# A change to a kernel

A Trainium2 kernel in raw Bass. Each change is traced through the code before it is run; then its result is given, and at the end why.

## The inputs

From the reference program:

~~~python
D_MODEL = 2048
BATCH = 1
SEQ = 256
DEPTH = 2
N_MIXERS = 2
HGRN_EXPAND = 128
HGRN_HEADS = D_MODEL // HGRN_EXPAND
HGRN_F_DIM = HGRN_HEADS * HGRN_EXPAND
HGRN_I_DIM = D_MODEL
HGRN_HEAD_I = HGRN_I_DIM // HGRN_HEADS
CHUNK = 64
CONV_WIDTH = 3
D_FF = 5632
EPS = 1e-6
N_HGRN = (DEPTH + 1) // 2
N_SC = DEPTH // 2
kernel_name = "hgrn2_shortconv_interleaved_trunk"
_drawn_inputs = setup_inputs
def setup_inputs(seed: int = 0) -> dict:
    key = jax.random.key(seed)
    ks = jax.random.split(key, 16)
    f32 = jnp.float32
    def w(k, shape, fan_in):
        return jax.random.normal(k, shape, f32) * (fan_in ** -0.5)
    def gain(k, shape):
        return 1.0 + 0.02 * jax.random.normal(k, shape, f32)
    return {
        "x": jax.random.normal(ks[0], (BATCH, SEQ, D_MODEL), f32),
        "norm_mix": gain(ks[1], (DEPTH, D_MODEL)),
        "norm_ffn": gain(ks[2], (DEPTH, D_MODEL)),
        "hgrn_w_in": w(ks[3], (N_HGRN, D_MODEL, 2 * HGRN_F_DIM + 2 * HGRN_I_DIM), D_MODEL),
        "hgrn_lb_table": 0.1 * jax.random.normal(ks[4], (DEPTH + 1, HGRN_F_DIM), f32),
        "hgrn_out_norm": gain(ks[5], (N_HGRN, HGRN_I_DIM)),
        "hgrn_w_out": w(ks[6], (N_HGRN, HGRN_I_DIM, D_MODEL), HGRN_I_DIM),
        "sc_w_in": w(ks[7], (N_SC, D_MODEL, 3 * D_MODEL), D_MODEL),
        "sc_conv": w(ks[8], (N_SC, CONV_WIDTH, D_MODEL), CONV_WIDTH),
        "sc_w_out": w(ks[9], (N_SC, D_MODEL, D_MODEL), D_MODEL),
        "ffn_w_up": w(ks[10], (DEPTH, D_MODEL, 2 * D_FF), D_MODEL),
        "ffn_conv": w(ks[11], (DEPTH, CONV_WIDTH, 2 * D_FF), CONV_WIDTH),
        "ffn_w_down": w(ks[12], (DEPTH, D_FF, D_MODEL), D_FF),
        "final_norm": gain(ks[13], (D_MODEL,)),
    }
def setup_inputs(seed=0):
    import zlib
    import numpy as np
    out = dict(_drawn_inputs(seed))
    spreads = {}
    factors = {'hgrn_lb_table': 7.612, 'hgrn_out_norm': 3.49, 'final_norm': 7.726, 'norm_ffn': 5.137}
    for name, (base, spread) in spreads.items():
        noise = np.random.default_rng([zlib.crc32(name.encode()), seed]).standard_normal(out[name].shape)
        drawn = base * np.exp(spread * noise) if base else spread * noise
        out[name] = __import__('jax').numpy.asarray(drawn.astype(out[name].dtype))
    for name, factor in factors.items():
        out[name] = (out[name] * factor).astype(out[name].dtype)
    return out
~~~

## The kernel

This version passes the check below. Parts that the changes do not touch are left out, as marked.

~~~python
from contextlib import ExitStack
import concourse.bass as bass
from concourse import mybir
F32 = mybir.dt.float32
F32R = mybir.dt.float32r
U8 = mybir.dt.uint8
ALU = mybir.AluOpType
ACT = mybir.ActivationFunctionType
P = 128
D = 2048
T = 256
FF = 5632
TAPS = 3
EPS = 1e-6
DT = D // P
FT = FF // P
HEADS = 16
TG = 4
# ... lines 19 to 23 left out
RING = 4
STAGES = 2
SETS = 2
RUN = 2
LEVELS = [1, 2, 4, 8, 16, 32, 64, 128]
HALF = P // 2
MASKS = (2 + len(LEVELS) - 1) * P
NORM_MIX, NORM_FFN, LB, OUT_NORM = 0, 2 * DT, 4 * DT, 7 * DT
# ... lines 32 to 35 left out
class Phase:
    def __init__(self, before, n, groups, k_tiles, scales=0, corrects=True, parts=2):
        self.n, self.groups, self.cpg, self.parts = n, groups, k_tiles // KC, parts
        self.cpi, self.api = groups * self.cpg, groups * parts
        self.scales, self.corrections = scales, self.api if corrects else 0
        self.c0 = before.c0 + before.n * before.cpi if before else 0
        self.a0 = before.a0 + before.n * before.api if before else 0
        self.scaled0 = before.scaled0 + before.n * before.scales if before else 0
        self.corr0 = before.corr0 + before.n * before.corrections if before else 0
        assert self.cpi % RING == 0 and self.c0 % RING == 0 and self.api % SETS == 0
# ... lines 46 to 57 stand in the diff
DOWN0 = Phase(UP0, 2, 2, FT, corrects=False)
SC_IN = Phase(DOWN0, 2, 6, DT, scales=6)
SC_OUT = Phase(SC_IN, 2, 2, DT, corrects=False)
UP1 = Phase(SC_OUT, 11, 2, DT, scales=2)
DOWN1 = Phase(UP1, 2, 2, FT, corrects=False, parts=1)
CHUNKS = DOWN1.c0 + DOWN1.n * DOWN1.cpi
# ... lines 64 to 67 left out
BOUND_AT = 1
SQUARES_AT = [1, 3, 4, 5]
SQUARES_BY = [4, 8, 16, 24, 32]
S_RS_HGRN = 0
WARM = 16
# ... lines 73 to 79 stand in the diff
RS_AT = 6
LATE_RS_AT = 8
S_RS_OUT = S_HGRN + HGRN_STAGES * HGRN_IN.n
S_RS_UP0, S_RS_SC, S_RS_UP1, S_H = (S_RS_OUT + n for n in (1, 2, 3, 4))
TURN_H_AT = [6, 9, 12, 15]
def loop(e, phase, body, peel_last=False):
    body(0, True)
    end = phase.n - peel_last
    if end > 2:
        with e.Fori(1, end) as i:
            body(i, False)
    elif end == 2:
# ... lines 92 to 94 left out
def trunk(nc, x, parameters, hgrn_w_in, hgrn_w_out, sc_w_in, sc_w_out, ffn_w_up, ffn_w_down, final_norm, identity,
          level_masks, out):
    with ExitStack() as ctx:
        def sb(name, shape, dt=F32):
            return ctx.enter_context(nc.sbuf_tensor(name, shape, dt))
        def sem(name):
            return ctx.enter_context(nc.semaphore(name))
# ... lines 102 to 105 left out
        def scratch(name, shape, dt=F32):
            return scratch_at.enter_context(nc.sbuf_tensor(name, shape, dt))
        fpre = scratch("fpre", [P, TG, T])
        suf = scratch("suf", [P, TG, T])
        qh = scratch("qh", [P, TG, T])
        kh = scratch("kh", [P, TG, T])
        ql = scratch("ql", [P, 2, TG, P])
        kl = scratch("kl", [P, 2, TG, P])
# ... lines 114 to 120 stand in the diff
        act_high = sb("act_high", [P, FT - DT, 2, T], F32R)
        h = sb("h", [P, DT, T])
        h_tok = scratch("h_tok", [P, T // P, D])
        final_w = scratch("final_w", [P, D])
        scratch_at.close()
        xn = sb("xn", [P, DT, 2, T], F32R)
        raw = sb("raw", [P, RING, KW, GW])
        w_parts = sb("w_parts", [P, RING, KW, 2, GW], F32R)
        corr = sb("corr", [P, TW, T])
        pad = sb("pad", [P, TG, T + TAPS - 1])
        ta = sb("ta", [P, TG, T])
        tb = sb("tb", [P, TG, T])
        sq_acc = sb("sq_acc", [P, 2, T])
# ... lines 134 to 146 left out
        side = ctx.enter_context(nc.psum_tensor("side", [P, STAGES, TG * T], F32))
        w_loaded = [sem(f"w_loaded{n}") for n in range(RING)]
# ... lines 149 to 155 left out
        hi_used = sem("hi_used")
        lo_used = sem("lo_used")
        acc_free = sem("acc_free")
        corr_ready = sem("corr_ready")
# ... lines 160 to 165 stand in the diff
        once_chain = sem("once_chain")
        lb_max_ready = sem("lb_max_ready")
        lb_exp_ready = sem("lb_exp_ready")
        h_ready = sem("h_ready")
        sq_ready = sem("sq_ready")
        sq_sum = sem("sq_sum")
# ... lines 172 to 175 left out
        act_ready = sem("act_ready")
        var_ready = sem("var_ready")
        std_ready = sem("std_ready")
        gate_sig = sem("gate_sig")
# ... lines 180 to 196 left out
        def at(i, per, first):
            return i * per + first
# ... lines 199 to 207 left out
        def _(sp):
            def stream(phase, w, column):
                def body(i, first):
                    for g in range(phase.groups):
                        for kk, (part, k, _, _) in enumerate(phase.steps(first, g)):
# ... lines 213 to 218 left out
                            sp.sem_inc(loads_begun, 1)
                            sp.dma_start(raw_slot(phase, c), rows_of(phase, w, k, part, column(i, g))) \
                                .then_inc(w_loaded[c % RING], 16)
# ... lines 222 to 243 left out
        def _(pool):
            for t in (ones, sq_acc, pad):
                nc.gpsimd.memset(t[:], 1.0 if t is ones else 0.0).then_inc(inits, 1)
            nc.gpsimd.memset(a_diag[:], 0.0).then_inc(inits, 1)
        @block.scalar
        def _(act_e):
            act_e.dma_start(par[:, 0:SC_CONV], parameters[:, 0:SC_CONV]).then_inc(par_loaded, 16)
            def split(i, phase, c):
                act_e.wait_ge(w_loaded[c % RING], at(i, 4 * phase.cpi, 16 * (c // RING + 1)))
                act_e.wait_ge(hi_used, at(i, phase.cpi, c + 1))
                nc.scalar.activation(w_parts[:, c % RING, :, 0, :], raw[:, c % RING], ACT.Copy).then_inc(hi_ready, 1)
            def correction(i, phase, g, part, c):
                done = hi_used if phase is HGRN_IN and g == V_GROUP else lo_used
                act_e.wait_ge(done, at(i, phase.cpi, c + 1 + RING))
                a = g * phase.parts + part
                act_e.wait_ge(acc_free, at(i, phase.api, phase.a0 + a + SETS))
# ... lines 260 to 266 left out
            def phase_of(phase, pieces, peel_last=False):
                def body(i, first):
                    for g in range(phase.groups):
                        for kk, (part, _, _, ends) in enumerate(phase.steps(first, g)):
                            c = phase.c0 + g * phase.cpg + kk
                            last = isinstance(i, int) and i * phase.cpi + c + RING >= CHUNKS
                            if not last:
                                split(i, phase, c + RING)
                            if ends and phase.corrections:
                                correction(i, phase, g, part, c)
                            pieces(i, first, g, kk)
                loop(act_e, phase, body, peel_last)
            def input_high_parts(g):
                act_e.wait_ge(x_loaded[g], 16)
                for part in range(TG // TW):
                    high_parts(g * TG + part * TW, NORM_MIX, TW).then_inc(input_hi_ready, 1)
            def root(n, width=T):
                act_e.wait_ge(var_ready, n + 1)
# ... lines 285 to 290 left out
            def residual(i, r, part, tile, weight):
                act_e.wait_ge(h_ready, at(i, 4, r + part + 1))
                high_parts(tile + part * TW, weight, TW).then_inc(xhi_ready, 1)
                nc.scalar.activation(ta[:, part * TW:(part + 1) * TW, :], h[:, bass.ds(tile + part * TW, TW), :],
                                     ACT.Square).then_inc(sq_ready, 1)
            def residual_phase(phase, r0, weight, rs_n=None, carry=None):
                def pieces(i, first, g, kk):
                    if carry and first:
                        carry(g, kk)
                    if rs_n is not None and first and (g, kk) == (0, RS_AT):
                        root(rs_n)
                    part, _, _, ends = phase.steps(first, g)[kk]
                    tile = i * (2 * TG) + g * TG
                    if rs_n is not None and kk == phase.cpg - 1:
                        for part in range(phase.parts):
                            residual(i, r0 + g * phase.parts, part, tile, weight)
                    elif rs_n is None and ends:
                        residual(i, r0 + g * phase.parts, part, tile, weight)
                phase_of(phase, pieces)
            def up_phase(phase, n, rs_n):
                def pieces(i, first, g, kk):
                    if first and (g, kk) == (0, RS_AT):
                        root(rs_n)
                    if (g, kk) == (1, 2):
                        act_e.wait_ge(conv_ready, at(i, 1, n + 1))
                        nc.scalar.activation(ta[:], ta[:], ACT.Silu).then_inc(silu_ready, 1)
                phase_of(phase, pieces)
            act_e.wait_ge(inits, 1)
            nc.scalar.activation(std[:, 0:1], ones[:, 0:1], ACT.Copy)
            act_e.wait_ge(par_loaded, 16)
            for c in range(RING):
                if c in X_BEFORE_SPLIT:
                    input_high_parts(X_BEFORE_SPLIT[c])
                split(0, HGRN_IN, c)
                if c == BOUND_AT:
                    act_e.wait_ge(lb_max_ready, 1)
                    nc.scalar.activation(lb_exp[:], lb_exp[:], ACT.Exp).then_inc(lb_exp_ready, 1)
            def output_steps(i, g, kk):
# ... lines 329 to 337 stand in the diff
                if first and g == 0 and kk in SQUARES_AT:
                    n = SQUARES_AT.index(kk)
                    if n >= 2:
                        act_e.wait_ge(sq_sum, n - 1)
                    nc.scalar.activation([ta, tb][n % 2][:], h[:, n * TG:(n + 1) * TG, :], ACT.Square) \
                        .then_inc(sq_ready, 1)
                if first and (g, kk) == (0, HGRN_IN.cpg - 1):
                    root(0, T + 2)
                if first and g == 1 and kk % 2 == 1:
                    tiles = slice(kk // 2 * TG, (kk // 2 + 1) * TG)
                    act_e.wait_ge(xn_ready, (kk // 2 + 1) * 2)
                    nc.scalar.activation(x_mirror[:, tiles], mirrored(xn[:, tiles, :, P:].bitcast(F32)), ACT.Copy) \
                        .then_inc(mirror_ready, 1)
                if (g, kk) in ((1, 0), (2, 0)):
                    act_e.wait_ge(scaled_ready, at(i, HGRN_IN.scales, g))
                    nc.scalar.activation(tb[:], ta[:], ACT.Sigmoid).then_inc(gate_sig, 1)
                if not first:
                    output_steps(i - 1, g, kk)
            phase_of(HGRN_IN, hgrn)
            residual_phase(HGRN_OUT, 0, NORM_FFN, rs_n=1, carry=lambda g, kk: output_steps(HGRN_IN.n - 1, g, kk))
            up_phase(UP0, 0, 2)
            residual_phase(DOWN0, 8, NORM_MIX + DT)
# ... lines 360 to 365 left out
            def final(i, first, g, kk):
                if first and (g, kk) == (0, 0):
                    act_e.wait_ge(lo_used, DOWN1.c0 + RING)
                    act_e.dma_start(final_w[:], final_norm.partition_broadcast(P)).then_inc(final_w_loaded, 16)
# ... lines 370 to 376 left out
            def squares(n, b):
                act_e.wait_ge(sum_ready, n * (T // P) + b + 1)
# ... lines 379 to 381 left out
            def finish(b):
                act_e.wait_ge(var_ready, 6 + b)
                nc.scalar.activation(std[:, b:b + 1], std[:, b:b + 1], ACT.Sqrt).then_inc(std_ready, 1)
                act_e.wait_ge(y_ready, 2 * (T // P))
                act_e.wait_ge(y_scale, b + 1)
                y = y_tok[:, b, 0:2 * GC]
                nc.scalar.activation(y, y, ACT.Copy, scale=rs[:, b:b + 1]).then_inc(y_scaled, 1)
                act_e.wait_ge(y_scaled, b + 1)
                act_e.dma_start(out[0].rearrange("(b p) n -> p b n", p=P)[:, b, 0:2 * GC], y).then_inc(y_stored, 16)
            phase_of(DOWN1, final, peel_last=True)
        @block.vector
        def _(dve):
            v = nc.vector
            links = [0, 0, 0]
            def link(ins, i):
                links[2] += 1
                ins.then_inc(chain, 1)
                dve.wait_ge(chain, at(i, links[1], links[0] + links[2]))
            def mark(ins):
                links[2] += 1
                return ins.then_inc(chain, 1)
            def await_mark(i):
                dve.wait_ge(chain, at(i, links[1], links[0] + links[2]))
            def phase_of(phase, pieces, peel_last=False, ahead=None, into=None):
                def body(i, first):
                    links[2] = 0
                    for g in range(phase.groups):
                        for kk, (part, _, _, ends) in enumerate(phase.steps(first, g)):
# ... lines 410 to 416 stand in the diff
                            if not last:
                                split(i, phase, c + RING)
                            if ends and phase.corrections and not early:
                                corrected(i, phase, g, part, into(g))
                            pieces(i, first, g, kk)
                    if first:
                        links[1] = links[2]
                    assert links[1] == links[2]
                links[1] = 0
                loop(dve, phase, body, peel_last)
                links[0] += phase.n * links[1]
                links[1] = links[2] = 0
            def split(i, phase, c):
                dve.wait_ge(hi_ready, at(i, phase.cpi, c + 1))
                dve.wait_ge(lo_used, at(i, phase.cpi, c + 1))
                v.tensor_tensor(w_parts[:, c % RING, :, 1, :], raw[:, c % RING],
                                w_parts[:, c % RING, :, 0, :].bitcast(F32), ALU.subtract).then_inc(lo_ready, 1)
            once_steps = [0]
            def then(ins):
                once_steps[0] += 1
                ins.then_inc(once_chain, 1)
                dve.wait_ge(once_chain, once_steps[0])
            def rms(n, stage, width=T):
                dve.wait_ge(stage_done, stage + 1)
# ... lines 441 to 444 left out
                v.sem_inc(stage_free, 1)
# ... lines 446 to 468 left out
            def add_squares(i, per, n, sums, src):
                dve.wait_ge(sq_ready, at(i, per, n + 1))
                dve.wait_ge(sq_sum, at(i, per, sums))
                v.tensor_tensor(sq_acc[:], sq_acc[:], src, ALU.add).then_inc(sq_sum, 1)
            def low_parts(tile, weight, n=TG):
                for j in range(n):
                    o = v.scalar_tensor_tensor(out=xn[:, bass.ds(tile + j, 1), 1, :], in0=h[:, bass.ds(tile + j, 1), :],
                                               scalar=par[:, bass.ds(weight + tile + j, 1)],
                                               in1=xn[:, bass.ds(tile + j, 1), 0, :].bitcast(F32),
                                               op0=ALU.mult, op1=ALU.subtract)
                o.then_inc(xn_ready, 1)
            def split_act(i, tile, src):
                dst = act[:, bass.ds(tile, TG), :, :]
                link(v.tensor_copy(dst[:, :, 0, :], src), i)
                v.tensor_tensor(dst[:, :, 1, :], src, dst[:, :, 0, :].bitcast(F32), ALU.subtract).then_inc(act_ready, 1)
            late = [0, 0]
            carried = []
            def convolve(link, dst, column, step, tiles=range(TG)):
                for tap in reversed(range(TAPS)):
                    for j in tiles:
                        w = par[:, bass.ds(column + tap * step + j, 1)]
                        src = pad[:, j, tap:tap + T]
                        if tap == TAPS - 1:
                            o = v.tensor_scalar(dst[:, j, :], src, w, None, ALU.mult)
                        else:
                            o = v.scalar_tensor_tensor(out=dst[:, j, :], in0=src, scalar=w, in1=dst[:, j, :],
                                                       op0=ALU.mult, op1=ALU.add)
                    if tap:
                        link(o)
                return o
            def normed(i, phase, r, sq, part, tile, weight):
# ... lines 500 to 506 stand in the diff
                        carry(g, kk)
                    if rs_n is not None and first and (g, kk) == (0, RS_AT):
                        rms(rs_n, rs_stage)
                    part, _, _, ends = phase.steps(first, g)[kk]
                    tile = i * (2 * TG) + g * TG
                    r, sq = (n0 + g * phase.parts for n0 in (r0, sq0))
                    if rs_n is not None and kk == phase.cpg - 1:
                        await_corrected(i, phase, g)
                        link(v.tensor_tensor(tb[:], tb[:], rs[:, None, 0:T].to_broadcast([P, TG, T]), ALU.mult), i)
                        for part in range(phase.parts):
                            dst = h[:, bass.ds(tile + part * TW, TW), :]
                            v.tensor_tensor(dst, dst, tb[:, part * TW:(part + 1) * TW, :], ALU.add).then_inc(h_ready, 1)
                        for part in range(phase.parts):
                            dve.wait_ge(h_ready, at(i, 4, r + part + 1))
                            normed(i, phase, r, sq, part, tile, weight)
                    elif rs_n is None and ends:
                        a = g * phase.parts + part
                        c = phase.c0 + g * phase.cpg + kk
                        dst = h[:, bass.ds(tile + part * TW, TW), :]
                        dve.wait_ge(lo_used, at(i, phase.cpi, c + 1 + RING))
                        link(v.tensor_tensor(dst, dst, acc[:, a % SETS, :, 0:T], ALU.add), i)
                        v.tensor_tensor(dst, dst, acc[:, a % SETS, :, T:], ALU.add).then_inc(h_ready, 1)
# ... lines 529 to 535 stand in the diff
                def late_steps(i, g, kk):
                    def late_link(ins):
                        late[1] += 1
                        ins.then_inc(late_chain, 1)
                        dve.wait_ge(late_chain, at(i, late_links, late_base + late[1]))
                    if g or kk > 4:
                        return
                    if kk == 0:
                        late[1] = 0
                        await_scaled(i, phase, 1)
                        convolve(late_link, tb, conv + FT + i * TG, 2 * FT, (0, 1))
                    elif kk == 1:
                        late_link(convolve(late_link, tb, conv + FT + i * TG, 2 * FT, (2, 3)))
                    elif kk == 2:
                        dve.wait_ge(silu_ready, at(i, 1, n + 1))
                        late_link(v.tensor_tensor(tb[:], ta[:], tb[:], ALU.mult))
                    elif kk == 3:
                        late_link(v.tensor_copy(act[:, bass.ds(i * TG, TG), 0, :], tb[:]))
                    else:
                        dst = act[:, bass.ds(i * TG, TG), :, :]
                        v.tensor_tensor(dst[:, :, 1, :], tb[:], dst[:, :, 0, :].bitcast(F32), ALU.subtract) \
                            .then_inc(act_ready, 1)
                        assert late[1] == late_links
                def pieces(i, first, g, kk):
# ... lines 560 to 568 left out
                    if (g, kk) == (1, 1):
                        convolve(lambda ins: link(ins, i), ta, conv + i * TG, 2 * FT, (2, 3)).then_inc(conv_ready, 1)
# ... lines 571 to 586 left out
            v.sem_inc(lo_ready, RING)
            v.sem_inc(acc_free, SETS)
            v.sem_inc(stage_free, STAGES)
# ... lines 590 to 607 left out
            def level_operands(i, m):
# ... lines 609 to 613 left out
                v.tensor_tensor(q_to, halves(qh[:], n)[:, :, 1], pre[:, :, 1], ALU.mult)
                if n == P:
                    v.tensor_tensor(kl[:, buf], kh[:, :, 0:P], suf[:, :, 0:P], ALU.mult).then_inc(qk_ready, 1)
                    return
                k_to = kl[:, buf].rearrange("p j (w z n) -> p j w z n", z=2, n=n)
                for b in range(T // P):
                    if n == 1:
                        o = v.tensor_copy(k_to[:, :, :, b], keys(kh, b, n))
                    else:
                        o = v.tensor_tensor(k_to[:, :, :, b], keys(kh, b, n), keys(suf, b, n), ALU.mult)
# ... lines 624 to 627 left out
                else:
                    dve.wait_ge(qk_ready, at(i, 1 + len(LEVELS), m + 2))
                    shape = [P, TG * T // (2 * n), n]
                    mark(v.tensor_tensor(su[:, :, 0], su[:, :, 0], pre[:, :, 1, n - 1:n].to_broadcast(shape),
                                         ALU.mult))
            def prefixes(i, m):
                n = LEVELS[m]
                pre = halves(fpre[:], n)
                shape = [P, TG * T // (2 * n), n]
                await_mark(i)
# ... lines 638 to 650 stand in the diff
                elif LEVELS[m] < P:
                    n = LEVELS[m]
                    at_mask = T + m * P
                    mask = masks[:, at_mask:at_mask + P].rearrange("p (w n) -> p w n", n=n)
                    o = v.copy_predicated(
                        a_diag[:].rearrange("p j b (w z n) -> p j (b w) z n", z=2, n=n)[:, :, :, 1],
                        mask[:, None].to_broadcast([P, TG, P // n, n]),
                        src[:, 0:TG * P].rearrange("p (j w n) -> p j w n", j=TG, n=n))
# ... lines 659 to 695 stand in the diff
                        dve.wait_ge(stage_free, at(i, HGRN_STAGES, S_HGRN + stage + 1 + STAGES))
            def hgrn(i, first, g, kk):
                n = g * HGRN_IN.cpg + kk - 2 * HGRN_IN.cpg
                if first and (g, kk) == (0, X_LATE_AT):
                    input_low_parts(X_LATE)
                if first and g == 0 and kk in SQUARES_AT:
                    n_sq = SQUARES_AT.index(kk)
                    dve.wait_ge(sq_ready, n_sq + 1)
                    src = [ta, tb][n_sq % 2]
                    then(v.tensor_tensor(sq_acc[:], sq_acc[:], src[:, 0:2, :], ALU.add))
                    then(v.tensor_tensor(sq_acc[:], sq_acc[:], src[:, 2:4, :], ALU.add))
                    if n_sq == DT // TG - 1:
                        then(v.tensor_copy(sq_mirror[:], mirrored(sq_acc[:, :, P:])))
# ... lines 709 to 717 stand in the diff
                    dve.wait_ge(inits, 4)
                    dve.wait_ge(masks_loaded, 16)
                    dve.wait_ge(conv_par_loaded, 16)
                if (g, kk) == (1, 0):
                    dve.wait_ge(gate_sig, at(i, 3, 1))
                    for j in range(TG):
                        c = bass.ds(i * TG + j, 1)
                        o = v.tensor_scalar(fpre[:, j, :], tb[:, j, :], one_less_lb[:, c], lb[:, c], ALU.mult, ALU.add)
# ... lines 726 to 748 stand in the diff
                if first and (g, kk) == (0, RS_AT):
                    rms(3, S_RS_SC)
                tile = i * (2 * TG) + (g // 3) * TG
                if g % 3 == 2 and kk == 0:
                    link(convolve(lambda ins: link(ins, i), tb, SC_CONV + tile, DT), i)
                if kk != last:
                    return
                if g % 3 == 0:
                    scaled(i, SC_IN, g, g, ta[:])
                elif g % 3 == 1:
# ... lines 759 to 761 left out
                    link(v.tensor_tensor(u, u, ta[:], ALU.mult), i)
                else:
                    scaled(i, SC_IN, g, g, ta[:])
                    await_scaled(i, SC_IN, g)
                    link(v.tensor_tensor(tb[:], ta[:], tb[:], ALU.mult), i)
                    split_act(i, tile, tb[:])
            phase_of(SC_IN, sc, into=lambda g: pad[:, :, TAPS - 1:] if g % 3 == 1 else ta)
            residual_phase(SC_OUT, 16, 24, NORM_FFN + DT)
            up_phase(UP1, UP0.n, 4, S_RS_UP1, FFN_CONV + TAPS * 2 * FT)
            carry = carried.pop()
            def final(i, first, g, kk):
# ... lines 773 to 776 left out
                if first and g == 0 and kk - 1 in TURN_H_AT:
                    m = TURN_H_AT.index(kk - 1)
                    dve.wait_ge(stage_done, S_H + m + 1)
# ... lines 780 to 783 left out
                    v.sem_inc(stage_free, 1)
# ... lines 785 to 795 left out
                dve.wait_ge(hi_used, DOWN1.c0 + (n + 1) * DOWN1.cpg + RING)
# ... lines 797 to 800 left out
                for b in range(T // P):
                    dve.wait_ge(sum_ready, n * (T // P) + b + 1)
                    if b == T // P - 1:
                        v.sem_inc(acc_free, 1)
# ... lines 805 to 809 left out
            def finish(n, g, b, cols):
                if b == 0:
                    dve.wait_ge(first_block_done, 1)
                else:
                    dve.wait_ge(hi_used, CHUNKS + RING)
                add_down(g, b, cols)
                dve.wait_ge(sq_tok_ready, n * (T // P) + b + 1)
                v.scalar_tensor_tensor(out=std[:, b:b + 1], in0=sq_tok[:, n, b:b + 1], scalar=1.0 / D,
                                       in1=sq_part[:, b:b + 1], op0=ALU.mult, op1=ALU.add).then_inc(var_ready, 1)
# ... lines 819 to 824 left out
                v.scalar_tensor_tensor(out=y_tok[:, b, cols], in0=h_tok[:, b, cols], scalar=rs[:, b:b + 1],
                                       in1=final_w[:, cols], op0=ALU.mult, op1=ALU.mult).then_inc(y_tok_ready, 1)
            phase_of(DOWN1, final, True)
        @block.tensor
        def _(pe):
            mm = nc.tensor.matmul
            def stage(s, steps, i=0, per=0):
                pe.wait_ge(stage_free, at(i, per, s + 1))
                for step in steps:
                    o = step(side[:, s % STAGES])
                o.then_inc(stage_done, 1)
# ... lines 836 to 842 left out
            def sum_squares(n, s, tokens_too=False):
                pe.wait_ge(sq_sum, SQUARES_BY[n])
# ... lines 845 to 877 left out
            def wide_tokens(to, c, src, k, begin, end, blocks=range(T // P)):
                w = w_parts[:, c % RING]
                for q in range(KC):
                    t = k * KC + q
                    hi, lo = (w[:, 2 * q:2 * q + 2, n, :] for n in range(2))
                    for b in blocks:
# ... lines 884 to 887 left out
                        high = mm(bank, x_lo, hi, start=False, stop=end and q == KC - 1)
                return low, high
            def last_chunks(to, c0, src, steps):
                for b in range(T // P):
                    for n, (_, k, begin, end) in enumerate(steps):
                        if b == 0:
                            pe.wait_ge(hi_ready, c0 + n + 1)
                            pe.wait_ge(lo_ready, c0 + n + 1 + RING)
                        low, high = wide_tokens(to, c0 + n, src, k, begin, end, [b])
# ... lines 897 to 899 left out
                        elif end:
                            high.then_inc(first_block_done, 1)
            def phase_of(phase, src, ready, ready0, per=1, rs=None, pieces=None, carry=None, rs_at=(0, RS_AT)):
                def between(i, first, g, kk):
                    if carry and first:
                        carry(g, kk)
                    if first and rs and (g, kk) == rs_at:
                        sum_squares(*rs)
                    if pieces:
                        pieces(i, first, g, kk)
                def body(i, first):
# ... lines 911 to 921 stand in the diff
                                if begin:
                                    pe.wait_ge(acc_free, at(i, phase.api, phase.a0 + a + 1))
                                need = k + 1 if phase.parts == 2 else k * KC // TG + 1
                                if first and g == 0 and need > seen:
# ... lines 926 to 929 left out
                                if phase is DOWN1:
                                    pe.wait_ge(lo_ready, at(i, phase.cpi, c + 1 + RING))
                                    low, high = wide_tokens(to, c, src, k, begin, end)
                                    low.then_inc(lo_used, 1)
                                    high.then_inc(hi_used, 1)
                                elif phase is HGRN_IN and g == V_GROUP:
                                    if first and part == 0:
                                        pe.wait_ge(mirror_ready, k + 1)
                                    pe.wait_ge(lo_ready, at(i, phase.cpi, c + 1 + RING))
                                    token_boths(to, c, src, k, begin)
                                else:
# ... lines 941 to 949 stand in the diff
                                    token_highs(to, c, src, k, end)
# ... lines 951 to 957 stand in the diff
            pe.sem_inc(hi_used, RING)
            pe.sem_inc(lo_used, RING)
            pe.wait_ge(inits, 1)
# ... lines 961 to 967 stand in the diff
                steps = []
                for j in range(TG):
                    for b, a, col, begin, end in ((0, a_diag[:, j, 0], 0, j % 2 == 0, True),
                                                  (0, a_off[:, j], P, False, False),
                                                  (1, a_diag[:, j, 1], P, False, True)):
                        steps.append(lambda to, j=j, b=b, a=a, col=col, begin=begin, end=end: mm(
                            to[:, j * T + col:j * T + col + P], vt[:, j, b], a, start=begin, stop=end,
                            skip_group_check=True))
                stage(S_HGRN + HGRN_STAGES - 1, steps, i, HGRN_STAGES)
            def hgrn(i, first, g, kk):
                if not first:
                    output(i - 1, g, kk)
                n = g * HGRN_IN.cpg + kk - 2 * HGRN_IN.cpg
                for s, (after, what, m) in enumerate(PLAN):
                    if n != after or what == OUTPUT:
                        continue
                    if what == LEVEL:
                        pe.wait_ge(qk_ready, at(i, 1 + len(LEVELS), m + 2))
                        if m < 0:
                            steps = [lambda to, j=j, b=b: mm(to[:, (2 * j + b) * P:(2 * j + b + 1) * P],
                                                             kl[:, 1, j] if b else kh[:, j, 0:P], qh[:, j, b * P:(b + 1) * P],
# ... lines 989 to 1012 left out
def kernel(**inputs):
# ... lines 1014 to 1027 left out
    args = [nc.dram_tensor(k, a.shape, mybir.dt.from_np(a.dtype), kind="ExternalInput").ap() for k, a in arrays.items()]
    args.append(nc.dram_tensor("out", (1, T, D), F32, kind="ExternalOutput").ap())
    trunk(nc, *args)
    return run_bass_kernel_spmd(nc, [arrays], core_ids=[0]).results[0]["out"]
~~~

## The check

Each version is built for the chip and then run in the instruction-level simulator with its race detector on. The run must end, and the outputs must be finite and agree with the reference within bounds. A version can fail by a data race, a semaphore race, a deadlock, NaN or inf, wrong values, a read of memory that it has not written, or a refusal by the build. The simulator fills memory that was never written with NaN and refuses most reads of bytes that still belong to an earlier tile. The race detector takes semaphore waits and drains, with what follows from them, as order. Queue order serves between TensorE's matmuls and transposes, except in the row-tile case below; on another engine it does not order a compute instruction's write after an earlier compute instruction's read, whatever the distance. It also counts as data races, when nothing orders them, two engines on one PSUM bank and 32-partition quadrant, reads included; two matmuls from different row tiles of one tiling mode into one bank and quadrant; and two Pool instructions in which different Q7 cores both read or both write the same 16 partitions, the cores being counted from each operand's start partition. A wait on an engine's compute instruction covers its earlier compute instructions. Most reads of SBUF or PSUM bytes last written under another tensor's name are refused, padding included.

## Change 1, to the kernel above

~~~diff
--- before.py
+++ after.py
@@ -46,12 +46,18 @@
     def steps(self, first, g):
         if self.parts == 1:
             order = [(0, k) for k in range(self.cpg)]
+        elif first and g == 0 and self is HGRN_OUT:
+            order = [(0, 0), (0, 1), (1, 0), (1, 1), (0, 2), (1, 2), (0, 3), (1, 3)]
         elif first and g == 0 and self.cpg == 8:
             order = [(0, 0), (0, 1), (1, 0), (0, 2), (1, 1), (0, 3), (1, 2), (1, 3)]
         else:
             order = [(part, k) for part in range(2) for k in range(self.cpg // 2)]
         last = self.cpg // self.parts - 1
         return [(part, k, k == 0, k == last) for part, k in order]
+    def runs(self, first, g, end):
+        single = self is DOWN1 or self is HGRN_IN and first and g == 0
+        paired = 0 if single else self.cpg - RUN if self is HGRN_OUT and first and g == 0 else end
+        return [range(k, k + RUN) for k in range(0, paired, RUN)] + [range(k, k + 1) for k in range(paired, end)]
 HGRN_IN = Phase(None, 4, 4, DT, scales=3)
 HGRN_OUT = Phase(HGRN_IN, 2, 2, DT)
 UP0 = Phase(HGRN_OUT, 11, 2, DT, scales=2)
@@ -73,7 +79,7 @@
 S_HGRN = S_RS_HGRN + 1
 LEVEL, OUTPUT = range(2)
 PLAN = [(2, LEVEL, -1), (3, LEVEL, 0), (5, LEVEL, 1), (6, LEVEL, 2), (8, LEVEL, 3), (10, LEVEL, 4),
-        (12, LEVEL, 5), (13, LEVEL, 6), (15, LEVEL, 7), (18, OUTPUT, 0)]
+        (12, LEVEL, 5), (13, LEVEL, 6), (15, LEVEL, 7), (17, OUTPUT, 0)]
 V_GROUP = 2
 LEAD = 2
 HGRN_STAGES = len(PLAN)
@@ -114,7 +120,6 @@
         vt = scratch("vt", [P, TG, 2, P])
         a_diag = scratch("a_diag", [P, TG, 2, P])
         a_off = scratch("a_off", [P, TG, P])
-        o_sb = scratch("o_sb", [P, TG, T])
         x_mirror = scratch("x_mirror", [P, DT, 2, P], F32R)
         sq_mirror = scratch("sq_mirror", [P, 2, P])
         scratch_at.close()
@@ -160,6 +165,7 @@
         scaled_ready = sem("scaled_ready")
         stage_done = sem("stage_done")
         stage_free = sem("stage_free")
+        stage_seen = sem("stage_seen")
         inits = sem("inits")
         chain = sem("chain")
         late_chain = sem("late_chain")
@@ -329,9 +335,11 @@
                 if (g, kk) == (0, 0):
                     act_e.wait_ge(scaled_ready, at(i, HGRN_IN.scales, 3))
                     nc.scalar.activation(tb[:], ta[:], ACT.Sigmoid).then_inc(gate_sig, 1)
-                if (g, kk) == (0, 3):
-                    act_e.wait_ge(stage_free, at(i, HGRN_STAGES, S_HGRN + HGRN_STAGES + STAGES))
-                    nc.scalar.activation(qh[:], o_sb[:], ACT.Square).then_inc(sq_ready, 1)
+                if (g, kk) == (0, 2):
+                    s = S_HGRN + HGRN_STAGES - 1
+                    act_e.wait_ge(stage_done, at(i, HGRN_STAGES, s + 1))
+                    nc.scalar.activation(qh[:], side[:, s % STAGES].rearrange("p (j t) -> p j t", j=TG), ACT.Square) \
+                        .then_inc(sq_ready, 1)
             def hgrn(i, first, g, kk):
                 if first and (g, kk) == (0, X_LATE_AT):
                     input_high_parts(X_LATE)
@@ -410,7 +418,7 @@
                             c = phase.c0 + g * phase.cpg + kk
                             last = isinstance(i, int) and i * phase.cpi + c + RING >= CHUNKS
                             if ahead:
-                                ahead(i, g, kk)
+                                ahead(i, first, g, kk)
                             early = first and phase is HGRN_IN and g == 0
                             if early and ends:
                                 corrected(i, phase, g, part, into(g))
@@ -500,7 +508,7 @@
                 dve.wait_ge(xhi_ready, at(i, 4, r + part + 1))
                 low_parts(tile + part * TW, weight, TW)
                 add_squares(i, 4, sq + part, sq + part, ta[:, part * TW:(part + 1) * TW, :])
-            def residual_phase(phase, r0, sq0, weight, rs_n=None, rs_stage=None):
+            def residual_phase(phase, r0, sq0, weight, rs_n=None, rs_stage=None, ahead=None):
                 carry = carried.pop() if carried else None
                 def pieces(i, first, g, kk):
                     if carry and first:
@@ -529,7 +537,7 @@
                         dve.wait_ge(h_ready, at(i, 4, r + part + 1))
                         v.sem_inc(acc_free, 1)
                         normed(i, phase, r, sq, part, tile, weight)
-                phase_of(phase, pieces, into=lambda g: tb)
+                phase_of(phase, pieces, ahead=ahead, into=lambda g: tb)
             def up_phase(phase, n, rs_n, rs_stage, conv):
                 late_links = 7
                 late_base = late[0]
@@ -638,13 +646,9 @@
                 mark(v.tensor_tensor(pre[:, :, 1], pre[:, :, 1], pre[:, :, 0, n - 1:n].to_broadcast(shape), ALU.mult))
             def take_stage(i, stage):
                 s = S_HGRN + stage
-                _, what, m = PLAN[stage]
+                _, _, m = PLAN[stage]
                 src = side[:, s % STAGES]
-                if what == OUTPUT:
-                    dve.wait_ge(stage_done, at(i, HGRN_STAGES, s + 1))
-                if what == OUTPUT:
-                    o = v.tensor_copy(o_sb[:], src.rearrange("p (j t) -> p j t", j=TG))
-                elif m < 0:
+                if m < 0:
                     mask = masks[:, None, 0:T].to_broadcast([P, TG, T])
                     o = v.copy_predicated(a_diag[:].rearrange("p j b t -> p j (b t)"), mask,
                                           src.rearrange("p (j t) -> p j t", j=TG))
@@ -659,37 +663,43 @@
                 else:
                     o = v.tensor_copy(a_off[:], src[:, 0:TG * P].rearrange("p (j t) -> p j t", j=TG))
                 o.then_inc(stage_free, 1)
+            late_links = 4
+            def late_link(i, ins):
+                late[1] += 1
+                ins.then_inc(late_chain, 1)
+                dve.wait_ge(late_chain, at(i, late_links, late[1]))
             def output_steps(i, g, kk):
-                late_links = 4
-                def late_link(ins):
-                    late[1] += 1
-                    ins.then_inc(late_chain, 1)
-                    dve.wait_ge(late_chain, at(i, late_links, late[1]))
                 if g:
                     return
                 if kk == 0:
                     late[1] = 0
+                    dve.wait_ge(stage_done, at(i, HGRN_STAGES, S_HGRN + HGRN_STAGES - 1))
+                    v.sem_inc(stage_seen, 1)
                     take_stage(i, HGRN_STAGES - 2)
+                if kk == 1:
+                    dve.wait_ge(gate_sig, at(i, 3, 3))
+                    late_link(i, v.tensor_tensor(tb[:], ta[:], tb[:], ALU.mult))
                 if kk == 2:
-                    dve.wait_ge(gate_sig, at(i, 3, 3))
-                    late_link(v.tensor_tensor(tb[:], ta[:], tb[:], ALU.mult))
-                    take_stage(i, HGRN_STAGES - 1)
-                    dve.wait_ge(stage_free, at(i, HGRN_STAGES, S_HGRN + HGRN_STAGES + STAGES))
+                    s = S_HGRN + HGRN_STAGES - 1
+                    o_t = side[:, s % STAGES].rearrange("p (j t) -> p j t", j=TG)
+                    dve.wait_ge(stage_done, at(i, HGRN_STAGES, s + 1))
                     for j in range(TG):
-                        o = v.scalar_tensor_tensor(out=tb[:, j, :], in0=o_sb[:, j, :],
+                        o = v.scalar_tensor_tensor(out=tb[:, j, :], in0=o_t[:, j, :],
                                                    scalar=par[:, bass.ds(OUT_NORM + i * TG + j, 1)], in1=tb[:, j, :],
                                                    op0=ALU.mult, op1=ALU.mult)
-                    late_link(o)
-                if kk == 3:
-                    late_link(v.tensor_copy(act[:, bass.ds(i * TG, TG), 0, :], tb[:]))
+                    late_link(i, o)
+                    late_link(i, v.tensor_copy(act[:, bass.ds(i * TG, TG), 0, :], tb[:]))
                     dst = act[:, bass.ds(i * TG, TG), :, :]
                     v.tensor_tensor(dst[:, :, 1, :], tb[:], dst[:, :, 0, :].bitcast(F32), ALU.subtract) \
                         .then_inc(act_ready, 1)
-                if kk == 4:
-                    dve.wait_ge(sq_ready, at(i, 1, 4 + 1))
-                    late_link(v.tensor_tensor(sq_acc[:], sq_acc[:], qh[:, 0:2, :], ALU.add))
-                    v.tensor_tensor(sq_acc[:], sq_acc[:], qh[:, 2:4, :], ALU.add).then_inc(sq_sum, 1)
-                    assert late[1] == late_links
+            def output_sums(i, g, kk):
+                if (g, kk) != (0, 4):
+                    return
+                dve.wait_ge(sq_ready, at(i, 1, 4 + 1))
+                v.sem_inc(stage_free, 1)
+                late_link(i, v.tensor_tensor(sq_acc[:], sq_acc[:], qh[:, 0:2, :], ALU.add))
+                v.tensor_tensor(sq_acc[:], sq_acc[:], qh[:, 2:4, :], ALU.add).then_inc(sq_sum, 1)
+                assert late[1] == late_links
             def last_take(i, g, kk):
                 for stage, (after, what, _) in enumerate(PLAN):
                     if what == LEVEL and g * HGRN_IN.cpg + kk - 2 * HGRN_IN.cpg == after + 2:
@@ -709,9 +719,6 @@
                     v.sem_inc(sq_sum, 1)
                 if first and (g, kk) == (0, last):
                     rms(0, S_RS_HGRN, T + 2)
-                for stage, (after, _, _) in enumerate(PLAN):
-                    if n == after + 1:
-                        take_stage(i, stage)
                 if kk == last and g != V_GROUP:
                     scaled(i, HGRN_IN, g, min(g, V_GROUP), ta[:])
                 if first and (g, kk) == (1, 0):
@@ -726,23 +733,37 @@
                     link(o, i)
                     v.tensor_scalar(kh[:], fpre[:], -1.0, 1.0, ALU.mult, ALU.add)
                     v.tensor_scalar(kl[:, 1], mirrored(fpre[:, :, P:]), -1.0, 1.0, ALU.mult, ALU.add)
-                for after, what, m in PLAN:
-                    if what == LEVEL and 0 <= m < len(LEVELS) - 1 and n == after - LEAD + 1:
-                        prefixes(i, m)
                 if not first:
-                    output_steps(i - 1, g, kk)
+                    output_sums(i - 1, g, kk)
                 if n == 0:
                     dve.wait_ge(gate_sig, at(i, 3, 2))
                     v.scalar_tensor_tensor(out=qh[:], in0=ta[:], scalar=float(P) ** -0.5, in1=tb[:],
                                            op0=ALU.mult, op1=ALU.mult).then_inc(qk_ready, 1)
                     dve.wait_ge(qk_ready, at(i, 1 + len(LEVELS), 1))
+            def levels(i, first, g, kk):
+                last_take(i, g, kk)
+                if not first:
+                    output_steps(i - 1, g, kk)
+                n = g * HGRN_IN.cpg + kk - 2 * HGRN_IN.cpg
+                done = [stage for stage, (after, what, _) in enumerate(PLAN) if what == LEVEL and n == after + 1]
+                for stage in done:
+                    dve.wait_ge(stage_done, at(i, HGRN_STAGES, S_HGRN + stage + 1))
+                    v.sem_inc(stage_seen, 1)
+                for after, what, m in PLAN:
+                    if what == LEVEL and 0 <= m < len(LEVELS) - 1 and n == after - LEAD + 1:
+                        prefixes(i, m)
                 for after, what, m in PLAN:
                     if what == LEVEL and m >= 0 and n == after - LEAD:
                         level_operands(i, m)
-            phase_of(HGRN_IN, hgrn, ahead=last_take, into=lambda g: ta)
+                for stage in done:
+                    take_stage(i, stage)
+            phase_of(HGRN_IN, hgrn, ahead=levels, into=lambda g: ta)
             late[0] += 4 * HGRN_IN.n
-            carried.append(lambda g, kk: output_steps(HGRN_IN.n - 1, g, kk))
-            residual_phase(HGRN_OUT, 0, 8, NORM_FFN, 1, S_RS_OUT)
+            carried.append(lambda g, kk: output_sums(HGRN_IN.n - 1, g, kk))
+            def last_output(i, first, g, kk):
+                if first:
+                    output_steps(HGRN_IN.n - 1, g, kk)
+            residual_phase(HGRN_OUT, 0, 8, NORM_FFN, 1, S_RS_OUT, ahead=last_output)
             up_phase(UP0, 0, 2, S_RS_UP0, FFN_CONV)
             residual_phase(DOWN0, 8, 16, NORM_MIX + DT)
             def sc(i, first, g, kk):
@@ -911,11 +932,10 @@
                     for g in range(phase.groups):
                         seen = 0
                         steps = phase.steps(first, g)
-                        run = 1 if phase in (HGRN_IN, HGRN_OUT, DOWN1) else RUN
                         ends_here = phase is DOWN1 and i == DOWN1.n - 1 and g == DOWN1.groups - 1
-                        for k0 in range(0, phase.cpg - RING * ends_here, run):
+                        for run in phase.runs(first, g, phase.cpg - RING * ends_here):
                             chunks = []
-                            for kk in range(k0, k0 + run):
+                            for kk in run:
                                 part, k, begin, end = steps[kk]
                                 c = phase.c0 + g * phase.cpg + kk
                                 a = g * phase.parts + part
@@ -941,9 +961,9 @@
                                     feature_highs(to, c, src, k, begin)
                                 chunks.append((c, to, k, end))
                             if phase is DOWN1:
-                                between(i, first, g, k0)
+                                between(i, first, g, run[0])
                                 continue
-                            for kk in range(k0, k0 + run - 1):
+                            for kk in run[:-1]:
                                 between(i, first, g, kk)
                             for c, to, k, end in chunks:
                                 if phase is HGRN_IN and g == V_GROUP:
@@ -951,7 +971,7 @@
                                 else:
                                     pe.wait_ge(lo_ready, at(i, phase.cpi, c + 1 + RING))
                                     feature_lows(to, c, src, k, end)
-                            between(i, first, g, k0 + run - 1)
+                            between(i, first, g, run[-1])
                         if ends_here:
                             last_chunks(acc[:, g % SETS], CHUNKS - RING, src, steps[-RING:])
                 loop(pe, phase, body)
@@ -961,7 +981,7 @@
             for _ in range(WARM):
                 mm(side[:, 0, 0:P], ones[:], ones[:], start=True, stop=True)
             def output(i, g, kk):
-                if (g, kk) != (0, 2):
+                if (g, kk) != (0, 1):
                     return
                 pe.wait_ge(acc_free, at(i, HGRN_IN.api, (V_GROUP + 1) * HGRN_IN.parts + SETS))
                 pe.wait_ge(stage_free, at(i, HGRN_STAGES, S_HGRN + HGRN_STAGES - 1 + STAGES))
~~~

### Trace

1. Hunks in order.
- `steps`/`runs`: new chunk order for HGRN_OUT's first group. HGRN_IN groups after the first, and most of HGRN_OUT, now run in pairs.
- `PLAN`: the output stage's position moves from 18 to 17.
- `o_sb` is removed from the scratch area.
- Semaphore `stage_seen` is added.
- ACT `output_steps`: at (0,2), waits `stage_done` and squares `side` straight into `qh`, instead of reading `o_sb` at (0,3).
- `phase_of` passes `first` to `ahead`; `residual_phase` takes `ahead`.
- `take_stage`: the output branch and its wait go.
- DVE `output_steps`: gate product at kk 1, and at kk 2 the product read from `side`. `output_sums` at kk 4 adds the squares and raises `stage_free`.
- `levels` gathers takes, prefixes and operands into `ahead`; `last_output` carries the last iteration into HGRN_OUT.
- PE: runs replace the fixed stride, and `output` fires at (0,1).

2. Chunk order. HGRN_OUT's first group gives (0,0),(0,1) | (1,0),(1,1) | (0,2),(1,2) | (0,3) | (1,3), with `paired` = 8-2 = 6. Could PE need k=3 of `act` before it is made? That is kk 6. DVE makes `act` tiles 12..15 in `last_output` at kk 2, after PE's output stage, which runs in `between` at kk 1. PE's chunks 2 to 5 need k at most 2, from earlier iterations. No cycle there. Both parts end once, at kk 6 and 7, with `k == last` = 3.

3. Paired runs in HGRN_IN, n = g*8+kk-16. DVE at n=3 waits for the stage planned after n=2, before it splits chunk n=7. PE in run (2,3) needs the hi and lo of n=3, split by ACT and DVE at n=-1. Even stages are issued in `for kk in run[:-1]`, odd ones after the lows. The latest, m=7 at n=15, is taken at (0,0) of the next iteration, whose split is for (0,4). PE reaches (3,7) with lo parts split at (3,3), so the wait is met. Part boundary kk=4 is even, so no run straddles a part.

4. Operands. `level_operands` runs at `n == after - LEAD`: m=0 at n=1, m=1 at n=3, m=7 at n=13. `qh` and `qk_ready` come at n=0 in `hgrn`, before n=1's `levels`. `fpre` is written at (1,0), n=-8. `prefixes(m)` runs at after-1: m=0 at n=2, one trip after its operands at n=1 and before m=1's at n=3. At n=4 the take for m=0 and the prefixes for m=1 both run, in that order of waits; these touch different buffers. The body of `level_operands` is partly left out, so its marks are not counted.

5. Stage counts. HGRN_STAGES = 10, S_HGRN = 1. For i=0 the output stage is s=10, slot `10 % 2` = 0. PE waits for `stage_free` S_HGRN+9+2 = 12: two initial, one from rms stage 0, nine level takes. All nine happen, the last at (0,0). PE's output at (0,1) can therefore issue. DVE's wait at (0,0) is `stage_done` 1+9 = 10, met by the ninth level stage. At kk 2 DVE and ACT both wait for `stage_done` 11. No deadlock: PE reaches (0,1) with lo parts split well before.

6. Release of the slot. `output_sums` waits `sq_ready` 5 (+i), then raises `stage_free`. That covers ACT's read by the semaphore, and DVE's own reads by the waits in `late_link`. PE's next write to slot 0 follows two stages later and is ordered. `qh` is rewritten by DVE at n=0, after its adds at kk 4; PE's reads of `qh` finished before stage 11 completed. This closes at `dve.wait_ge(sq_ready, at(i, 1, 4 + 1))`.

7. `tb` and `ta`. ACT writes `tb` at (0,0) and raises `gate_sig`; DVE waits `gate_sig` 3 at kk 1, then multiplies with `late_link`. `ta` is next written by `corrected` for group 0 part 0 at kk 3, after that link. `late_links` = 4: kk 1 one, kk 2 two, kk 4 one. The assertion holds.

8. Two readers of the output stage. `side` is [P, 2, 1024] F32, so a slot is 4096 bytes, two banks on all four quadrants. ACT reads slot 0: `act_e.wait_ge(stage_done, at(i, HGRN_STAGES, s + 1))`, then `activation(qh[:], side[:, s % STAGES]..., ACT.Square)`. DVE reads the same slot: `dve.wait_ge(stage_done, at(i, HGRN_STAGES, s + 1))`, then four `scalar_tensor_tensor` with `in0=o_t[:, j, :]`. j=0,1 read the first bank and j=2,3 the second. Does anything put one after the other?

9. DVE before ACT: ACT ahead of its Square at (0,2) waits for `gate_sig`'s source `scaled_ready` at (0,0), for `w_loaded` and `hi_used` in `split`, and for `stage_done` 11. `hi_used` up to chunk (0,2) comes from PE highs, whose lo waits concern chunks split by DVE at least several trips earlier. None needs DVE's product at kk 2, which raises only `late_chain` and, later, `act_ready`.

10. ACT before DVE: DVE at kk 2 runs `ahead` before `split`. Its last wait on ACT is `hi_ready` for the split of kk 1 (chunk (0,5)) and `gate_sig` 3. ACT's Square comes after its split at kk 2, later than both. The only signal of the Square is `sq_ready`, which DVE first waits for in `output_sums` at kk 4. So neither direction is ordered, and the common `stage_done` 11 releases both together.

11. Legality of that pair. The Trainium skill's PSUM page says ScalarE and VectorE reading the same bank and quadrant at once raise `PSUM_COLLISION`, read against read included. The check counts the same pair as a data race. Before the change only DVE read the slot, copying into `o_sb`, and ACT squared SBUF data; the removed copy was what kept the engines apart.

12. Remaining places. `stage_seen` has increments and no waits, so it cannot be raced on. The `scalar_tensor_tensor` has one PSUM tensor input and the SBUF tensor `tb`, which is legal. Removing `o_sb` only shrinks the scratch area. The HGRN_OUT copy of the last output repeats step 8 with ACT's `carry` at (0,2) and DVE's `last_output` at kk 2, with the same missing order.

13. Weighing. The counts and buffers of steps 2 to 7 hold, and no wait is starved. The unordered ScalarE and VectorE reads of `side` slot 0, first met while i=1 handles output 0, stand on every schedule as far as ordering goes. The forecast is a PSUM bank conflict reported as a data race.

Verdict before the run: it fails with a data race (chance of passing: 5 in 100).

### Result

The version failed with a data race.

~~~text
PsumBankConflict: PSUM bank conflict (core 0): Activation READ(side) and the earlier DVE READ(side) both use PSUM bank 4, partitions 0-31, and nothing orders them: the earlier instruction is DVE instruction #144 and engine Activation is only synchronized with DVE instructions through #139.
Prior Instruction I-4284 : DVE TensorScalarPtr out=[dt.float32@tb_set+256:[[1024, 128], [1, 256]]] in=[dt.float32@side_set+256:[[2048, 128], [1, 256]], dt.float32@par_set:R[DVE_tmp_4289][[704, 128], [1, 1]], dt.float32@tb_set+256:[[1024, 128], [1, 256]]] op0=AluOpType.mult reverse0=False op1=AluOpType.mult reverse1=False apply_transpose=False is_tensor_scalar_addr=False is_scalar_tensor_tensor=True is_tensor_tensor_scan=False negate_second_output=False 
Current Instruction I-2096 : ACT Activation wait:S[stage_done]>=R[Activation_tmp_2093] out=[dt.float32@qh_set:[[1024, 128], [1, 1024]]] in=[dt.float32@side_set:[[2048, 128], [1, 1024]], 0, 1, 0] func=ActivationFunctionType.Square  update:S[sq_ready]++1
~~~

## Trying a fix

Steps 8 to 11 found this fault. DVE instruction #144, an `in0=o_t[:, j, :]` product, is the earlier READ(side); the Square `Activation` is the current one. Its knowledge of DVE ends at #139, and `stage_done` releases both onto bank 4. DVE must wait for `sq_ready` before reading; the shared helper also mends HGRN_OUT's copy.

~~~diff
--- before.py
+++ after.py
@@ -684,4 +684,5 @@
                     o_t = side[:, s % STAGES].rearrange("p (j t) -> p j t", j=TG)
                     dve.wait_ge(stage_done, at(i, HGRN_STAGES, s + 1))
+                    dve.wait_ge(sq_ready, at(i, 1, 4 + 1))
                     for j in range(TG):
                         o = v.scalar_tensor_tensor(out=tb[:, j, :], in0=o_t[:, j, :],
~~~

Four early squares plus one per output make `sq_ready` 5 + i exactly when that Square has finished, so DVE's reads follow it. The new risk is a cycle: ACT's split at kk 2 needs PE highs through chunk 2, whose earlier lows DVE split trips before, and PE's output needs only the take at kk 0. Neither needs DVE's kk 2. Buffer reuse in the reordered levels recounts clean; a later hidden fault remains possible. Chance of passing: 86 in 100.

The patched version passed the check.

The run confirms that waiting for `sq_ready` before the four products cures the fault without a deadlock; the patched version was not run on a chip. The direct reads stay; DVE's products and its split at kk 2 now follow the Square. The forecast's "needs only the take at kk 0" is false: PE's `output` also waits for `acc_free`, and its `stage_free` counts earlier takes. "Buffer reuse in the reordered levels recounts clean" rests partly on left-out lines of `level_operands`.

## Why change 1 failed

The deciding rule is printed in the check and in the Trainium skill's PSUM page: two engines on one bank and 32-partition quadrant conflict when nothing orders them, reads included.

Before the change only DVE read the output slot, and ACT squared `o_sb` after a wait for `stage_free`.

A chip would be harmed whenever the reads overlap: the skill page measured `PSUM_COLLISION` (status 1004) and wrong data for a ScalarE read with a VectorE read.

The trace in hindsight. The forecast was right. Steps 8 to 11 decided it.

Step 10 is too narrow in "The only signal of the Square is `sq_ready`": that is the only semaphore which the Square itself raises, but a later wait also covers it. ACT's split at kk 3, chunk (0,7), follows the Square and raises `hi_ready`, and DVE waits for it in its own split at kk 3. That still comes after DVE's reads at kk 2, so the finding stands.

Step 12's second place, through `last_output` and `carry`, uses the same `output_steps`, so the patched version orders it too. Step 9 carries the repair: since the Square needs nothing from DVE's kk 2, DVE can wait for it there. The passing run settles, for the simulator, the doubts on stage counts, deadlock and links in steps 2 to 7.

To carry over. When a change removes a copy out of PSUM and lets ScalarE and VectorE both read one bank in the same 32-partition quadrant, look for a wait, direct or through a chain of waits, that orders one reader after the other; a shared wait on the producing matmul only releases them together.
